# A change to a kernel

A Trainium2 kernel in Tile for eight cores. Each change is traced through the code before it is run; then its result is given, and at the end why.

## The inputs

From the reference program:

~~~python
D_MODEL = 2048
BATCH = 1
SEQ = 256
DEPTH = 1
N_Q_HEADS = 32
N_KV_HEADS = 4
GROUP = N_Q_HEADS // N_KV_HEADS
HEAD_DIM = 64
ATTN_WIDTH = N_Q_HEADS * HEAD_DIM
KV_WIDTH = N_KV_HEADS * HEAD_DIM
WINDOW = 128
BLOCK = 128
NEG_INF = -1e30
N_BUCKETS = 32
MAX_DISTANCE = 128
LRU_WIDTH = D_MODEL
LRU_BLOCKS = 16
LRU_BLOCK_W = LRU_WIDTH // LRU_BLOCKS
CONV_WIDTH = 4
LRU_C = 8.0
D_FF = 4 * D_MODEL
EPS = 1e-6
IN_SPLITS = (LRU_WIDTH, LRU_WIDTH, ATTN_WIDTH, KV_WIDTH, KV_WIDTH, D_MODEL, D_MODEL)
IN_WIDTH = sum(IN_SPLITS)
kernel_name = "hybrid_rglru_swa_sink_sqrelu_adaln"
_drawn_inputs = setup_float32
def setup_float32(seed: int = 0) -> dict:
    key = jax.random.key(0)
    ks = jax.random.split(key, 24)
    f32 = jnp.float32
    L, D = DEPTH, D_MODEL
    def nrm(k, shape, scale):
        return jax.random.normal(k, shape, f32) * scale
    a_c = jax.random.uniform(ks[12], (L, LRU_WIDTH), f32, 0.9, 0.999)
    a0 = a_c ** (1.0 / LRU_C)
    lam = jnp.log(a0) - jnp.log1p(-a0)
    return {
        "x": nrm(ks[0], (BATCH, SEQ, D), 1.0),
        "c": nrm(ks[1], (BATCH, D), 1.0),
        "w_ada": nrm(ks[2], (L, D, 6 * D), 0.5 * D ** -0.5),
        "b_ada": nrm(ks[3], (L, 6 * D), 0.02),
        "norm1_g": 1.0 + nrm(ks[4], (L, D), 0.02),
        "w_in": nrm(ks[5], (L, D, IN_WIDTH), D ** -0.5),
        "conv_w": nrm(ks[6], (L, CONV_WIDTH, LRU_WIDTH), CONV_WIDTH ** -0.5),
        "conv_b": nrm(ks[7], (L, LRU_WIDTH), 0.02),
        "lru_wa": nrm(ks[8], (L, LRU_BLOCKS, LRU_BLOCK_W, LRU_BLOCK_W), LRU_BLOCK_W ** -0.5),
        "lru_ba": nrm(ks[9], (L, LRU_WIDTH), 0.02),
        "lru_wx": nrm(ks[10], (L, LRU_BLOCKS, LRU_BLOCK_W, LRU_BLOCK_W), LRU_BLOCK_W ** -0.5),
        "lru_bx": nrm(ks[11], (L, LRU_WIDTH), 0.02),
        "lru_lambda": lam,
        "w_lru_out": nrm(ks[13], (L, LRU_WIDTH, D), LRU_WIDTH ** -0.5),
        "w_attn_out": nrm(ks[14], (L, ATTN_WIDTH, D), ATTN_WIDTH ** -0.5),
        "attn_sinks": nrm(ks[15], (L, N_Q_HEADS), 1.0),
        "rel_bias": nrm(ks[16], (N_BUCKETS, N_Q_HEADS), 0.5),
        "w_out": nrm(ks[17], (L, D, D), D ** -0.5),
        "norm2_g": 1.0 + nrm(ks[18], (L, D), 0.02),
        "w_ff1": nrm(ks[19], (L, D, D_FF), D ** -0.5),
        "w_ff2": nrm(ks[20], (L, D_FF, D), D_FF ** -0.5),
        "final_g": 1.0 + nrm(ks[21], (D,), 0.02),
    }
def setup_float32(seed=0):
    import zlib
    import numpy as np
    out = dict(_drawn_inputs(seed))
    spreads = {}
    factors = {'norm1_g': 8.0,
     'conv_b': 5.788,
     'lru_wa': 2.769,
     'lru_ba': 44.347,
     'lru_bx': 8.0,
     'attn_sinks': 44.551,
     'rel_bias': 3.551,
     'norm2_g': 16.76,
     'final_g': 7.754}
    for name, (base, spread) in spreads.items():
        noise = np.random.default_rng([zlib.crc32(name.encode()), seed]).standard_normal(out[name].shape)
        drawn = base * np.exp(spread * noise) if base else spread * noise
        out[name] = __import__('jax').numpy.asarray(drawn.astype(out[name].dtype))
    for name, factor in factors.items():
        out[name] = (out[name] * factor).astype(out[name].dtype)
    return out
def setup_inputs():
    return {k: jnp.asarray(v).astype(jnp.bfloat16) for k, v in setup_float32(0).items()}
~~~

## The kernel

This version passes the check below. Parts that the changes do not touch are left out, as marked.

~~~python
import math
import numpy as np
import ml_dtypes
import concourse.bass as bass
from concourse import mybir
BF = mybir.dt.bfloat16
F32 = mybir.dt.float32
AF = mybir.ActivationFunctionType
ALU = mybir.AluOpType
AX = mybir.AxisListType
SH = ("core_a", "core_b", "hbm")
ALL = [list(range(8))]
NEG = -1e30
EPS = 1e-6
def input_shard_spec():
    return {
        "conv_w": (None, None, SH),
        "conv_b": (None, SH),
        "lru_wa": (None, SH, None, None),
        "lru_wx": (None, SH, None, None),
# ... lines 21 to 24 left out
        "w_attn_out": (None, None, SH),
# ... lines 26 to 30 left out
        "w_ff1": (None, None, SH),
        "w_ff2": (None, SH, None),
    }
def _bucket_onehot():
    oh = np.zeros((33, 384), np.float32)
    for m in range(384):
        rel = 255 - m
        if 0 <= rel < 128:
# ... lines 39 to 43 left out
            oh[b, m] = 1.0
        else:
            oh[32, m] = 1.0
    return oh
def kernel(tc, ins, outs):
    nc = tc.nc
    V, S, G, P, Q = nc.vector, nc.scalar, nc.gpsimd, nc.tensor, nc.sync
    bfn = ml_dtypes.bfloat16
    idn_d = nc.inline_tensor(np.eye(128, dtype=np.float32).astype(bfn), name="c_idn")
    jrev_d = nc.inline_tensor(np.eye(128, dtype=np.float32)[::-1].copy().astype(bfn), name="c_jrev")
    oh_d = nc.inline_tensor(_bucket_onehot().astype(bfn), name="c_oh")
    idf_d = nc.inline_tensor(np.eye(128, dtype=np.float32), name="c_idf")
    import contextlib
    es = contextlib.ExitStack()
    with es:
        cst = es.enter_context(tc.sbuf_pool(name="cst", bufs=1))
        wp = es.enter_context(tc.sbuf_pool(name="wp", bufs=12))
        wk = es.enter_context(tc.sbuf_pool(name="wk", bufs=1))
# ... lines 62 to 67 stand in the diff
            V.tensor_tensor(t, y, y, ALU.mult)
            V.tensor_tensor(t, t, x, ALU.mult)
            V.tensor_scalar(t, t, -0.5, 1.5, ALU.mult, ALU.add)
            V.tensor_tensor(y, y, t, ALU.mult)
        def pst(name="mm", dt=F32, n=512):
            return ps.tile([128, n], dt, tag="mm", name=name)
        def pat(name="at", dt=F32, n=512):
            return pa.tile([128, n], dt, tag="at", name=name)
        pid = nc.sync.partition_id()
        col = pid * 256
        kvc = (pid // 2) * 64
        hist = []
        DEPTH = 5
        def wload(out, in_):
            d = Q.dma_start(out=out, in_=in_)
            if len(hist) >= DEPTH:
                tc.add_manual_dep(d.ins, hist[-DEPTH].ins.name, mybir.DependencyInfo(mybir.DependencyClass.Sync, mybir.DependencyReason.DATA), reason="depth")
            hist.append(d)
            return d
        def wtile(name):
# ... lines 88 to 144 stand in the diff
        G.dma_start(out=oh[:], in_=oh_d[:])
        rbx = cst.tile([33, 4], BF, name="rbx")
        V.memset(rbx[32:33, :], NEG)
        G.dma_start(out=rbx[0:32, :], in_=ins["rel_bias"][:, :])
# ... lines 149 to 174 stand in the diff
        ctmp = cst.tile([128, 16], F32, name="ctmp")
        V.scalar_tensor_tensor(ctmp[:], tcv[:], 1.0, par[:, 0:16], ALU.add, ALU.mult)
        V.tensor_scalar(cact[:], ctmp[:], 0.5, None, ALU.mult)
        hb = cst.tile([128, 4], F32, name="hb")
        V.tensor_scalar(hb[:], par[:, 42:46], 0.5, None, ALU.mult)
        ss = cst.tile([128, 2], F32, name="ss")
        rs = cst.tile([128, 2], F32, name="rs")
        rq = cst.tile([128, 2], F32, name="rq")
        rt = cst.tile([128, 2], F32, name="rt")
# ... lines 184 to 216 stand in the diff
        V.tensor_copy(B1[:].rearrange("p (r t) -> p r t", t=2), m1all[:, :, 0:2])
        hT = wk.tile([128, 16, 256], BF, tag="bD", name="hT")
        for k in range(16):
            if k % 3 == 2:
                S.activation(hT[:, k, :], xnT[:, k, :], AF.Identity, bias=B1[:, k:k + 1], scale=G1[:, k:k + 1])
            else:
                V.tensor_scalar(hT[:, k, :], xnT[:, k, :], G1[:, k:k + 1], B1[:, k:k + 1], ALU.mult, ALU.add)
        def proj(w, c0, out_ap):
# ... lines 225 to 306 stand in the diff
        qT = wk.tile([128, 2, 256], BF, name="qT")
# ... lines 308 to 315 stand in the diff
        for st in range(2):
            P.transpose(pv[:, st * 128:(st + 1) * 128], kvT[:, st * 128:(st + 1) * 128], idn[:])
        vd = wk.tile([128, 2, 128], BF, name="vd")
# ... lines 319 to 361 stand in the diff
        for b in range(2):
            V.tensor_tensor(nm[:, b * 4:b * 4 + 4], mx[:, b * 4:b * 4 + 4], snk[:], ALU.max)
        V.tensor_scalar(nm[:], nm[:], -1.0, None, ALU.mult)
        for b in range(2):
            V.tensor_tensor(es_[:, b * 4:b * 4 + 4], nm[:, b * 4:b * 4 + 4], snk[:], ALU.add)
        S.activation(es_[:], es_[:], AF.Exp)
        Pb = wk.tile([128, 4, 128], BF, name="Pb0")
        Pc = wk.tile([128, 4, 256], BF, name="Pb1")
        for h in range(4):
            S.activation(Pb[:, h, :], Ls[0][:, h * 128:(h + 1) * 128], AF.Exp, bias=nm[:, h:h + 1], accum_out=ls[:, h:h + 1])
        for h in range(4):
            S.activation(Pc[:, h, :], Ls[1 + h // 2][:, (h % 2) * 256:(h % 2) * 256 + 256], AF.Exp, bias=nm[:, 4 + h:5 + h], accum_out=ls[:, 4 + h:5 + h])
        V.tensor_tensor(ls[:], ls[:], es_[:], ALU.add)
        V.reciprocal(ls[:], ls[:])
# ... lines 376 to 381 stand in the diff
            for h in range(4):
                src = Pb[:, h, :] if blk == 0 else Pc[:, h, kc * 128:(kc + 1) * 128]
                P.matmul(pt[:, h * 128:(h + 1) * 128], lhsT=src, rhs=dg[:, blk * 4 + h, :], start=True, stop=True)
            pts = wk.tile([128, 512], BF, name="pts%d%d" % (blk, kc))
            if kc == 0:
                V.tensor_copy(pts[:], pt[:])
# ... lines 388 to 393 stand in the diff
            if blk == 0:
                P.matmul(O[:], lhsT=vd[:, 0, :], rhs=PTs[0][:], start=True, stop=True)
            else:
                P.matmul(O[:], lhsT=vd[:, 0, :], rhs=PTs[1][:], start=True, stop=False)
                P.matmul(O[:], lhsT=vd[:, 1, :], rhs=PTs[2][:], start=False, stop=True)
            Ov = O[:].rearrange("p (t u q) -> p t u q", t=2, u=2)
            V.tensor_copy(attT[0:64, :, blk * 128:(blk + 1) * 128], Ov[0:64, :, 0, :])
# ... lines 401 to 527 stand in the diff
            a5 = a5b[:, h]
            for j in range(4):
                wv = w_f2[j][:].rearrange("p (k n) -> p k n", k=8)
                p2 = pst("p2")
# ... lines 532 to 552 stand in the diff
        obb = wk.tile([128, 2, 8, 256], BF, tag="bD", name="obb")
# ... lines 554 to 560 stand in the diff
            V.tensor_tensor(xf[:], xf[:], xmn[:, h, :], ALU.add)
            sq2 = wk.tile([128, 256], BF, name="sq2_%d" % h)
            S.activation(sq2[:], xf[:], AF.Square, accum_out=pay[:, 128:129])
            V.tensor_tensor(pay[:, 0:128].bitcast(BF), xf[:], fgb[:], ALU.mult)
            fr = frb[:, h]
            allgather(fr, pay[:], "e6%d" % h)
            s8 = wk.tile([128, 1], F32, name="s8_%d" % h)
            V.tensor_reduce(s8[:], fr[:, :, 128:129].rearrange("p r o -> p (r o)"), AX.X, ALU.add)
            V.tensor_scalar(s8[:], s8[:], 1.0 / 2048, EPS, ALU.mult, ALU.add)
            s9 = wk.tile([128, 2], F32, name="s9_%d" % h)
            rsqrt(s9[:, 0:1], s8[:], s9[:, 1:2])
            ob = obb[:, h]
            V.tensor_scalar(ob, fr[:, :, 0:128].bitcast(BF), s9[:, 0:1], None, ALU.mult)
            Q.dma_start(out=outs[0][0, h * 128:(h + 1) * 128, :], in_=ob.rearrange("p r d -> p (r d)"))
~~~

## The check

Each version is built for the chip and then run in the instruction-level simulator with its race detector on. The run must end, and the outputs must be finite and agree with the reference within bounds. A version can fail by a data race, a semaphore race, a deadlock, NaN or inf, wrong values, a read of memory that it has not written, or a refusal by the build. The simulator fills memory that was never written with NaN and refuses most reads of bytes that still belong to an earlier tile. Tile gives a tile its slot at its first write; tiles of one tag take their slots in the order in which the code first writes them, while other ready work may be reordered; a deadlock over slots is found when the kernel is built.

## Change 1, to the kernel above

~~~diff
--- before.py
+++ after.py
@@ -62,6 +62,7 @@
         ps = es.enter_context(tc.psum_pool(name="ps", bufs=4))
         pa = es.enter_context(tc.psum_pool(name="pa", bufs=4))
         dr = es.enter_context(tc.tile_pool(name="dr", bufs=1, space=bass.MemoryType.DRAM))
+        es.enter_context(tc.manual_schedule(engines={mybir.EngineType.PE}))
         def rsqrt(y, x, t):
             S.activation(y, x, AF.Sqrt)
             V.reciprocal(y, y)
@@ -88,57 +89,56 @@
             return wp.tile([128, 4096], BF, tag="w", name=name)
         prm = cst.tile([64, 128], BF, name="prm")
         S.dma_start(out=prm[0:16, :], in_=ins["c"][0].rearrange("(k p) -> k p", p=128))
+        idn = cst.tile([128, 128], BF, name="idn")
+        S.dma_start(out=idn[:], in_=idn_d[:])
         x_sb = wk.tile([128, 2, 2048], BF, tag="bA", name="x_sb")
         for st in range(2):
             for hf in range(2):
                 wload(x_sb[:, st, hf * 1024:(hf + 1) * 1024], ins["x"][0, st * 128:(st + 1) * 128, hf * 1024:(hf + 1) * 1024])
-        idn = cst.tile([128, 128], BF, name="idn")
-        S.dma_start(out=idn[:], in_=idn_d[:])
-        lamt = cst.tile([128, 2], BF, name="lamt")
         S.dma_start(out=prm[16:32, :], in_=ins["norm1_g"][0].rearrange("(k p) -> k p", p=128))
-        G.dma_start(out=prm[32:40, :], in_=ins["conv_w"][0].rearrange("w (t p) -> (w t) p", p=128))
-        G.dma_start(out=prm[40:42, :], in_=ins["conv_b"][0].rearrange("(t p) -> t p", p=128))
+        S.dma_start(out=prm[32:40, :], in_=ins["conv_w"][0].rearrange("w (t p) -> (w t) p", p=128))
+        S.dma_start(out=prm[40:42, :], in_=ins["conv_b"][0].rearrange("(t p) -> t p", p=128))
         G.dma_start(out=prm[42:44, :], in_=ins["lru_ba"][0].rearrange("(t p) -> t p", p=128))
         G.dma_start(out=prm[44:46, :], in_=ins["lru_bx"][0].rearrange("(t p) -> t p", p=128))
         G.dma_start(out=prm[46:48, :], in_=ins["lru_lambda"][0].rearrange("(t p) -> t p", p=128))
         G.dma_start(out=prm[48:50, :], in_=ins["norm2_g"][0].rearrange("(t p) -> t p", p=128))
-        for sg in range(6):
-            Q.dma_start(out=prm[50 + 2 * sg:52 + 2 * sg, :], in_=ins["b_ada"][0, bass.ds(col + sg * 2048, 256)].rearrange("(t p) -> t p", p=128))
+        def kpn(ap, k):
+            return ap.rearrange("(k p) n -> p k n", p=128)
         def ada_load(sg, name):
             t = wtile(name)
-            src = ins["w_ada"][0].rearrange("(k p) n -> p k n", p=128)
+            src = kpn(ins["w_ada"][0], 16)
             for q in range(4):
                 wload(t[:].rearrange("p (k n) -> p k n", k=16)[:, q * 4:q * 4 + 4, :], src[:, q * 4:q * 4 + 4, bass.ds(col + sg * 2048, 256)])
             return t
-        def win_load(c0, name, n=256, dyn=None):
+        def win_load(c0, name):
             t = wtile(name)
-            src = ins["w_in"][0].rearrange("(k p) n -> p k n", p=128)
+            src = kpn(ins["w_in"][0], 16)
             for q in range(4):
                 wload(t[:].rearrange("p (k n) -> p k n", k=16)[:, q * 4:q * 4 + 4, :], src[:, q * 4:q * 4 + 4, bass.ds(col + c0, 256)])
             return t
         def sq_load(nm):
             t = wtile(nm)
-            src = ins[nm][0].rearrange("(k p) n -> p k n", p=128)
+            src = kpn(ins[nm][0], 16)
             for q in range(4):
                 wload(t[:].rearrange("p (k n) -> p k n", k=16)[:, q * 4:q * 4 + 4, :], src[:, q * 4:q * 4 + 4, :])
             return t
         w_sh1 = ada_load(0, "w_sh1")
+        for t in range(2):
+            Q.dma_start(out=prm[50 + 6 * t:56 + 6 * t, :], in_=ins["b_ada"][0].rearrange("(g c) -> g c", g=6)[:, bass.ds(col + t * 128, 128)])
         w_sc1 = ada_load(1, "w_sc1")
-        w_lx = win_load(0, "w_lx")
         w_kv = wtile("w_kv")
         kvv = w_kv[:, 0:2048].rearrange("p (k n) -> p k n", k=16)
-        srck = ins["w_in"][0].rearrange("(k p) n -> p k n", p=128)
+        srck = kpn(ins["w_in"][0], 16)
         for q in range(2):
             wload(kvv[:, q * 8:q * 8 + 8, 0:64], srck[:, q * 8:q * 8 + 8, bass.ds(kvc + 6144, 64)])
             wload(kvv[:, q * 8:q * 8 + 8, 64:128], srck[:, q * 8:q * 8 + 8, bass.ds(kvc + 6400, 64)])
         w_q = win_load(4096, "w_q")
+        xs = wk.tile([128, 2, 256], BF, name="xs")
+        Q.dma_start(out=xs[:], in_=ins["x"][0].rearrange("(t p) d -> p t d", p=128)[:, :, bass.ds(col, 256)])
+        w_lx = win_load(0, "w_lx")
         w_gt = win_load(2048, "w_gt")
         w_ga = win_load(6656, "w_ga")
         w_gb = win_load(8704, "w_gb")
-        wa = cst.tile([128, 2, 128], BF, name="wa")
-        wx = cst.tile([128, 2, 128], BF, name="wx")
-        G.dma_start(out=wa[:], in_=ins["lru_wa"][0].rearrange("b i j -> i b j"))
-        G.dma_start(out=wx[:], in_=ins["lru_wx"][0].rearrange("b i j -> i b j"))
         jrev = cst.tile([128, 128], BF, name="jrev")
         G.dma_start(out=jrev[:], in_=jrev_d[:])
         oh = cst.tile([33, 384], BF, name="oh")
@@ -149,26 +149,26 @@
         rows = cst.tile([1, 256 + 4], BF, name="rows")
         G.dma_start(out=rows[0:1, 0:256], in_=ins["final_g"][:].unsqueeze(0))
         G.dma_start(out=rows[0:1, 256:260], in_=ins["attn_sinks"][:, :])
-        g2row = cst.tile([1, 256], BF, name="g2row")
-        Q.dma_start(out=g2row[:], in_=ins["b_ada"][0:1, bass.ds(col + 5 * 2048, 256)])
+        wa = cst.tile([128, 2, 128], BF, name="wa")
+        wx = cst.tile([128, 2, 128], BF, name="wx")
+        S.dma_start(out=wa[:], in_=ins["lru_wa"][0].rearrange("b i j -> i b j"))
+        S.dma_start(out=wx[:], in_=ins["lru_wx"][0].rearrange("b i j -> i b j"))
         idf = cst.tile([128, 128], F32, name="idf")
-        G.dma_start(out=idf[:], in_=idf_d[:])
-        xs = wk.tile([128, 2, 256], BF, name="xs")
-        Q.dma_start(out=xs[:], in_=ins["x"][0].rearrange("(t p) d -> p t d", p=128)[:, :, bass.ds(col, 256)])
+        S.dma_start(out=idf[:], in_=idf_d[:])
         ones_r = cst.tile([1, 128], BF, name="ones_r")
         V.memset(ones_r[:], 1.0)
         ones_c = cst.tile([128, 1], BF, name="ones_c")
         V.memset(ones_c[:], 1.0)
-        ones8 = cst.tile([8, 128], F32, name="ones8")
-        V.memset(ones8[:], 1.0)
+        ones_f = cst.tile([128, 128], F32, name="ones_f")
+        V.memset(ones_f[:], 1.0)
+        xp = wk.tile([128, 2, 260], BF, name="xp")
+        V.memset(xp[:, :, 0:3], 0.0)
+        kd = wk.tile([128, 2, 256], BF, name="kd")
+        V.memset(kd[:], 0.0)
         pp = pat("pp", BF, 1024)
         P.transpose(pp[:, 0:62], prm[0:62, :], idn[0:62, 0:62])
         par = cst.tile([128, 64], F32, name="par")
         V.tensor_copy(par[:, 0:62], pp[:, 0:62])
-        sp = cst.tile([128, 2], F32, name="sp")
-        hc = cst.tile([128, 2], F32, name="hc")
-        S.activation(sp[:], par[:, 46:48], AF.Softplus, scale=-1.0)
-        V.tensor_scalar(hc[:], sp[:], -4.0, None, ALU.mult)
         tcv = cst.tile([128, 16], F32, name="tcv")
         S.activation(tcv[:], par[:, 0:16], AF.Tanh, scale=0.5)
         cact = cst.tile([128, 16], BF, name="cact")
@@ -184,33 +184,63 @@
         xn = wk.tile([128, 2, 2048], BF, tag="bB", name="xn")
         S.activation(xn[:, 0, :], x_sb[:, 0, :], AF.Square, accum_out=ss[:, 0:1])
         V.scalar_tensor_tensor(xn[:, 1, :], x_sb[:, 1, :], 1.0, x_sb[:, 1, :], ALU.mult, ALU.mult, accum_out=ss[:, 1:2])
+        V.tensor_scalar(rs[:], ss[:], 1.0 / 2048, EPS, ALU.mult, ALU.add)
+        rsqrt(rq[:], rs[:], rt[:])
         xnT = wk.tile([128, 16, 256], BF, tag="bC", name="xnT")
         for st in range(2):
-            V.tensor_scalar(rs[:, st:st + 1], ss[:, st:st + 1], 1.0 / 2048, EPS, ALU.mult, ALU.add)
-            rsqrt(rq[:, st:st + 1], rs[:, st:st + 1], rt[:, st:st + 1])
             V.tensor_scalar(xn[:, st, :], x_sb[:, st, :], rq[:, st:st + 1], None, ALU.mult)
-            for hf in range(2):
+        sp = cst.tile([128, 2], F32, name="sp")
+        hc = cst.tile([128, 2], F32, name="hc")
+        S.activation(sp[:], par[:, 46:48], AF.Softplus, scale=-1.0)
+        V.tensor_scalar(hc[:], sp[:], -4.0, None, ALU.mult)
+        for hf in range(2):
+            for st in range(2):
                 pt = pst("xt", BF, 1024)
                 for j in range(8):
                     k = hf * 8 + j
                     P.transpose(pt[:, j * 128:(j + 1) * 128], xn[:, st, k * 128:(k + 1) * 128], idn[:])
-                eng = V.tensor_copy if hf == 0 else S.copy
+                eng = V.tensor_copy if st == 0 else S.copy
                 eng(xnT[:, hf * 8:hf * 8 + 8, st * 128:(st + 1) * 128], pt[:].rearrange("p (k s) -> p k s", k=8))
-        def ada_gemv(t, out_ps, c0, first, last):
+        def ada_gemv(t, out_ps, c0):
             w = t[:].rearrange("p (k n) -> p k n", k=16)
             for j in range(2):
                 for k in range(16):
                     P.matmul(out_ps[:, c0 + j:c0 + j + 1], lhsT=w[:, k, j * 128:(j + 1) * 128], rhs=cact[:, k:k + 1], start=(k == 0), stop=(k == 15))
+        def allgather(dst, src, stream, pat_="R p f -> S p R f"):
+            with tc.collective(replica_groups=ALL, shared_outs=[dst], sems=1, stream=stream) as cc:
+                (recv,) = cc.sems
+                cc.remote_dma_broadcast_einops(dst, src, remote_sem=recv, repeat=pat_)
+                cc.wait_inc(recv, 16, acquire=[dst])
         pm = pat("pm")
-        ada_gemv(w_sh1, pm, 0, True, False)
-        ada_gemv(w_sc1, pm, 2, False, True)
+        ada_gemv(w_sh1, pm, 0)
+        ada_gemv(w_sc1, pm, 2)
         md1 = cst.tile([128, 4], F32, name="md1")
-        V.tensor_tensor(md1[:], pm[:, 0:4], par[:, 50:54], ALU.add)
+        bav = par[:, 50:62].rearrange("p (t g) -> p g t", t=2)
+        V.tensor_tensor(md1[:].rearrange("p (g t) -> p g t", t=2), pm[:, 0:4].rearrange("p (g t) -> p g t", t=2), bav[:, 0:2, :], ALU.add)
         m1all = cst.tile([128, 8, 4], F32, name="m1all")
-        with tc.collective(replica_groups=ALL, shared_outs=[m1all[:]], sems=1, stream="e1") as cc:
-            (recv,) = cc.sems
-            cc.remote_dma_broadcast_einops(m1all[:], md1[:], remote_sem=recv, repeat="R p f -> S p R f")
-            cc.wait_inc(recv, 16, acquire=[m1all[:]])
+        allgather(m1all[:], md1[:], "e1")
+        prb = pat("prb")
+        P.matmul(prb[0:4, 0:384], lhsT=rbx[:], rhs=oh[:], start=True, stop=True)
+        rev = cst.tile([4, 384], BF, name="rev")
+        V.tensor_copy(rev[:], prb[0:4, 0:384])
+        rev_d = dr.tile([4, 384], BF, name="rev_d")
+        S.dma_start(out=rev_d[:], in_=rev[:])
+        band = cst.tile([128, 4, 256], BF, name="band")
+        rap = rev_d[:]
+        S.dma_start(out=band[:], in_=bass.AP(rap.tensor, rap.offset, [[1, 128], [384, 4], [1, 256]]))
+        prw = pat("prw")
+        P.matmul(prw[:, 0:260], lhsT=ones_r[:], rhs=rows[:], start=True, stop=True)
+        fgb = cst.tile([128, 256], F32, name="fgb")
+        V.tensor_copy(fgb[:], prw[:, 0:256])
+        snk = cst.tile([128, 4], F32, name="snk")
+        V.tensor_copy(snk[:], prw[:, 256:260])
+        diag = cst.tile([128, 8, 128], BF, name="diag")
+        for w in range(4):
+            for t in range(2):
+                V.tensor_scalar(diag[:, w * 2 + t, :], idn[:], par[:, 32 + w * 2 + t:33 + w * 2 + t], None, ALU.mult)
+        sel = cst.tile([128, 128], BF, name="sel")
+        V.tensor_copy(sel[:, 0:64], idn[:, 0:64])
+        V.tensor_copy(sel[:, 64:128], idn[:, 0:64])
         G1 = cst.tile([128, 16], F32, name="G1")
         B1 = cst.tile([128, 16], F32, name="B1")
         V.scalar_tensor_tensor(G1[:].rearrange("p (r t) -> p r t", t=2), m1all[:, :, 2:4], 1.0, par[:, 16:32].rearrange("p (r t) -> p r t", t=2), ALU.add, ALU.mult)
@@ -225,82 +255,11 @@
             wv = w[:].rearrange("p (k n) -> p k n", k=16)
             for k in range(16):
                 P.matmul(out_ap, lhsT=wv[:, k, c0:c0 + 128], rhs=hT[:, k, :], start=(k == 0), stop=(k == 15))
-        diag = cst.tile([128, 8, 128], BF, name="diag")
-        for w in range(4):
-            for t in range(2):
-                V.tensor_scalar(diag[:, w * 2 + t, :], idn[:], par[:, 32 + w * 2 + t:33 + w * 2 + t], None, ALU.mult)
-        sel = cst.tile([128, 128], BF, name="sel")
-        V.tensor_copy(sel[:, 0:64], idn[:, 0:64])
-        V.tensor_copy(sel[:, 64:128], idn[:, 0:64])
-        prb = pat("prb")
-        P.matmul(prb[0:4, 0:384], lhsT=rbx[:], rhs=oh[:], start=True, stop=True)
-        rev = cst.tile([4, 384], BF, name="rev")
-        V.tensor_copy(rev[:], prb[0:4, 0:384])
-        rev_d = dr.tile([4, 384], BF, name="rev_d")
-        G.dma_start(out=rev_d[:], in_=rev[:])
-        band = cst.tile([128, 4, 256], BF, name="band")
-        rap = rev_d[:]
-        G.dma_start(out=band[:], in_=bass.AP(rap.tensor, rap.offset, [[1, 128], [384, 4], [1, 256]]))
-        prw = pat("prw")
-        P.matmul(prw[:, 0:260], lhsT=ones_r[:], rhs=rows[:], start=True, stop=True)
-        fgb = cst.tile([128, 256], F32, name="fgb")
-        V.tensor_copy(fgb[:], prw[:, 0:256])
-        snk = cst.tile([128, 4], F32, name="snk")
-        V.tensor_copy(snk[:], prw[:, 256:260])
-        pxs = pat("pxs", BF, 1024)
-        for t in range(2):
-            for st in range(2):
-                P.transpose(pxs[:, t * 256 + st * 128:t * 256 + st * 128 + 128], xs[:, st, t * 128:(t + 1) * 128], idn[:])
-        xT = wk.tile([128, 2, 256], BF, name="xT")
-        V.tensor_copy(xT[:], pxs[:, 0:512].rearrange("p (t s) -> p t s", t=2))
-        cb = wk.tile([128, 16, 128], BF, name="cb")
-        G.tensor_copy(cb[:], cact[:].unsqueeze(2).to_broadcast([128, 16, 128]))
-        xp = wk.tile([128, 2, 260], BF, name="xp")
-        V.memset(xp[:, :, 0:3], 0.0)
-        plx = pst("plx")
-        for t in range(2):
-            proj(w_lx, t * 128, plx[:, t * 256:(t + 1) * 256])
-        S.copy(xp[:, :, 3:259], plx[:].rearrange("p (t s) -> p t s", t=2))
-        pxc = pst("pxc")
-        for t in range(2):
-            for w in range(4):
-                P.matmul(pxc[:, t * 256:(t + 1) * 256], lhsT=diag[:, w * 2 + t, :], rhs=xp[:, t, w:w + 256], start=(w == 0), stop=(w == 3))
-        xcb = wk.tile([128, 2, 256], BF, name="xcb")
-        for t in range(2):
-            S.activation(xcb[:, t, :], pxc[:, t * 256:(t + 1) * 256], AF.Identity, bias=par[:, 40 + t:41 + t])
         pkv = pst("pkv")
         for k in range(16):
             P.matmul(pkv[:, 0:256], lhsT=kvv[:, k, :], rhs=hT[:, k, :], start=(k == 0), stop=(k == 15))
         kvT = wk.tile([128, 256], BF, name="kvT")
         V.tensor_copy(kvT[:], pkv[:, 0:256])
-        pr = pat("pr")
-        pi = pat("pi")
-        for t in range(2):
-            P.matmul(pr[:, t * 256:(t + 1) * 256], lhsT=wa[:, t, :], rhs=xcb[:, t, :], start=True, stop=True)
-            P.matmul(pi[:, t * 256:(t + 1) * 256], lhsT=wx[:, t, :], rhs=xcb[:, t, :], start=True, stop=True)
-        tr = wk.tile([128, 2, 256], F32, tag="f1", name="tr")
-        ti = wk.tile([128, 2, 256], F32, name="ti")
-        aa = wk.tile([128, 2, 256], F32, name="aa")
-        th = wk.tile([128, 2, 256], F32, tag="f2", name="th")
-        for t in range(2):
-            S.activation(tr[:, t, :], pr[:, t * 256:(t + 1) * 256], AF.Tanh, bias=hb[:, t:t + 1], scale=0.5)
-            S.activation(ti[:, t, :], pi[:, t * 256:(t + 1) * 256], AF.Tanh, bias=hb[:, 2 + t:3 + t], scale=0.5)
-        for t in range(2):
-            S.activation(aa[:, t, :], tr[:, t, :], AF.Exp, bias=hc[:, t:t + 1], scale=hc[:, t:t + 1])
-            S.activation(th[:, t, :], tr[:, t, :], AF.Tanh, bias=hc[:, t:t + 1], scale=hc[:, t:t + 1])
-        mu = wk.tile([128, 2, 256], F32, tag="f3", name="mu")
-        V.tensor_tensor(mu[:], aa[:], aa[:], ALU.mult)
-        V.scalar_tensor_tensor(mu[:], mu[:], 1.0, th[:], ALU.add, ALU.mult)
-        V.tensor_scalar(mu[:], mu[:], -0.25, 0.0, ALU.mult, ALU.max)
-        S.activation(mu[:], mu[:], AF.Sqrt)
-        V.memset(mu[:, :, 0:1], 0.5)
-        uu = wk.tile([128, 2, 256], F32, tag="f4", name="uu")
-        for t in range(2):
-            V.scalar_tensor_tensor(uu[:, t, :], pxc[:, t * 256:(t + 1) * 256], par[:, 40 + t:41 + t], mu[:, t, :], ALU.add, ALU.mult)
-        V.scalar_tensor_tensor(uu[:], ti[:], 1.0, uu[:], ALU.add, ALU.mult)
-        hs = wk.tile([128, 2, 256], F32, name="hs")
-        for t in range(2):
-            V.tensor_tensor_scan(hs[:, t, :], aa[:, t, :], uu[:, t, :], 0.0, ALU.mult, ALU.add)
         pq = pst("pq")
         for t in range(2):
             proj(w_q, t * 128, pq[:, t * 256:(t + 1) * 256])
@@ -308,8 +267,6 @@
         S.activation(qT[:], pq[:].rearrange("p (t s) -> p t s", t=2), AF.Copy, scale=0.125)
         pkd = pat("pkd")
         P.matmul(pkd[:, 0:256], lhsT=sel[:], rhs=kvT[:], start=True, stop=True)
-        kd = wk.tile([128, 2, 256], BF, name="kd")
-        G.memset(kd[:], 0.0)
         V.tensor_copy(kd[0:64, 0, :], pkd[0:64, 0:256])
         V.tensor_copy(kd[64:128, 1, :], pkd[64:128, 0:256])
         pv = pat("pv", BF, 1024)
@@ -319,43 +276,30 @@
         pvv = pv[:, 0:256].rearrange("p (t d) -> p t d", t=2)
         V.tensor_copy(vd[:, :, 0:64], pvv[:, :, 64:128])
         V.tensor_copy(vd[:, :, 64:128], pvv[:, :, 64:128])
-        pgt = pst("pgt")
-        for t in range(2):
-            proj(w_gt, t * 128, pgt[:, t * 256:(t + 1) * 256])
-        gx = wk.tile([128, 512], F32, name="gx")
-        gw = wk.tile([128, 512], F32, name="gw")
-        S.activation(gx[:], pgt[:], AF.Square)
-        V.tensor_scalar(gw[:], gx[:], 0.044715, 1.0, ALU.mult, ALU.add)
-        V.tensor_tensor(gw[:], gw[:], pgt[:], ALU.mult)
-        S.activation(gw[:], gw[:], AF.Tanh, scale=0.7978845608028654)
-        V.scalar_tensor_tensor(gx[:], gw[:], 1.0, pgt[:], ALU.add, ALU.mult)
-        recg = wk.tile([128, 2, 256], BF, name="recg")
-        V.scalar_tensor_tensor(recg[:].rearrange("p t s -> p (t s)"), gx[:], 0.5, hs[:].rearrange("p t s -> p (t s)"), ALU.mult, ALU.mult)
-        recA = wk.tile([128, 8, 512], BF, tag="bB", name="recA")
-        def allgather(dst, src, stream, pat_="R p f -> S p R f"):
-            with tc.collective(replica_groups=ALL, shared_outs=[dst], sems=1, stream=stream) as cc:
-                (recv,) = cc.sems
-                cc.remote_dma_broadcast_einops(dst, src, remote_sem=recv, repeat=pat_)
-                cc.wait_inc(recv, 16, acquire=[dst])
-        allgather(recA[:], recg[:].rearrange("p t s -> p (t s)"), "e2a")
+        plx = pst("plx")
+        for t in range(2):
+            proj(w_lx, t * 128, plx[:, t * 256:(t + 1) * 256])
+        S.copy(xp[:, :, 3:259], plx[:].rearrange("p (t s) -> p t s", t=2))
         mx = wk.tile([128, 8], F32, name="mx")
         Ls = []
         for blk, hp in ((0, 0), (1, 0), (1, 1)):
             L = pat("L")
-            if blk == 0:
-                for h in range(4):
-                    o = L[:, h * 128:(h + 1) * 128]
-                    P.matmul(o, lhsT=qT[:, h // 2, 0:128], rhs=kd[:, h % 2, 0:128], start=True, stop=False)
-                    P.matmul(o, lhsT=jrev[:], rhs=band[:, h, 128:256], start=False, stop=True)
-                V.tensor_reduce(mx[:, 0:4], L[:].rearrange("p (h k) -> p h k", h=4), AX.X, ALU.max)
-            else:
-                for i in range(2):
-                    h = hp * 2 + i
-                    o = L[:, i * 256:(i + 1) * 256]
-                    P.matmul(o, lhsT=qT[:, h // 2, 128:256], rhs=kd[:, h % 2, 0:256], start=True, stop=False)
-                    P.matmul(o, lhsT=jrev[:], rhs=band[:, h, 0:256], start=False, stop=True)
-                V.tensor_reduce(mx[:, 4 + hp * 2:6 + hp * 2], L[:].rearrange("p (h k) -> p h k", h=2), AX.X, ALU.max)
+            n = 4 if blk == 0 else 2
+            w = 512 // n
+            for i in range(n):
+                h = hp * 2 + i
+                o = L[:, i * w:(i + 1) * w]
+                P.matmul(o, lhsT=qT[:, h // 2, blk * 128:blk * 128 + 128], rhs=kd[:, h % 2, 0:w], start=True, stop=False)
+                P.matmul(o, lhsT=jrev[:], rhs=band[:, h, 256 - w:256], start=False, stop=True)
+            V.tensor_reduce(mx[:, blk * 4 + hp * 2:blk * 4 + hp * 2 + n], L[:].rearrange("p (h k) -> p h k", h=n), AX.X, ALU.max)
             Ls.append(L)
+        pxc = pst("pxc")
+        for t in range(2):
+            for w in range(4):
+                P.matmul(pxc[:, t * 256:(t + 1) * 256], lhsT=diag[:, w * 2 + t, :], rhs=xp[:, t, w:w + 256], start=(w == 0), stop=(w == 3))
+        xcb = wk.tile([128, 2, 256], BF, name="xcb")
+        for t in range(2):
+            S.activation(xcb[:, t, :], pxc[:, t * 256:(t + 1) * 256], AF.Identity, bias=par[:, 40 + t:41 + t])
         nm = wk.tile([128, 8], F32, name="nm")
         es_ = wk.tile([128, 8], F32, name="es_")
         ls = wk.tile([128, 8], F32, name="ls")
@@ -376,6 +320,40 @@
         dg = wk.tile([128, 8, 128], BF, name="dg")
         for i in range(8):
             V.tensor_scalar(dg[:, i, :], idn[:], ls[:, i:i + 1], None, ALU.mult)
+        pgt = pst("pgt")
+        proj(w_gt, 0, pgt[:, 0:256])
+        pr = pat("pr")
+        pi = pat("pi")
+        for t in range(2):
+            P.matmul(pr[:, t * 256:(t + 1) * 256], lhsT=wa[:, t, :], rhs=xcb[:, t, :], start=True, stop=True)
+            P.matmul(pi[:, t * 256:(t + 1) * 256], lhsT=wx[:, t, :], rhs=xcb[:, t, :], start=True, stop=True)
+        proj(w_gt, 128, pgt[:, 256:512])
+        tr = wk.tile([128, 2, 256], F32, tag="f1", name="tr")
+        ti = wk.tile([128, 2, 256], F32, name="ti")
+        aa = wk.tile([128, 2, 256], F32, name="aa")
+        th = wk.tile([128, 2, 256], F32, tag="f2", name="th")
+        for t in range(2):
+            S.activation(tr[:, t, :], pr[:, t * 256:(t + 1) * 256], AF.Tanh, bias=hb[:, t:t + 1], scale=0.5)
+        for t in range(2):
+            S.activation(aa[:, t, :], tr[:, t, :], AF.Exp, bias=hc[:, t:t + 1], scale=hc[:, t:t + 1])
+            S.activation(th[:, t, :], tr[:, t, :], AF.Tanh, bias=hc[:, t:t + 1], scale=hc[:, t:t + 1])
+        for t in range(2):
+            S.activation(ti[:, t, :], pi[:, t * 256:(t + 1) * 256], AF.Tanh, bias=hb[:, 2 + t:3 + t], scale=0.5)
+        mu = wk.tile([128, 2, 256], F32, tag="f3", name="mu")
+        V.tensor_tensor(mu[:], aa[:], aa[:], ALU.mult)
+        V.scalar_tensor_tensor(mu[:], mu[:], 1.0, th[:], ALU.add, ALU.mult)
+        V.tensor_scalar(mu[:], mu[:], -0.25, 0.0, ALU.mult, ALU.max)
+        S.activation(mu[:], mu[:], AF.Sqrt)
+        V.memset(mu[:, :, 0:1], 0.5)
+        ix = wk.tile([128, 2, 256], F32, name="ix")
+        uu = wk.tile([128, 2, 256], F32, tag="f4", name="uu")
+        for t in range(2):
+            V.tensor_scalar(ix[:, t, :], pxc[:, t * 256:(t + 1) * 256], par[:, 40 + t:41 + t], None, ALU.add)
+        V.scalar_tensor_tensor(ix[:], ti[:], 1.0, ix[:], ALU.add, ALU.mult)
+        V.tensor_tensor(uu[:], ix[:], mu[:], ALU.mult)
+        hs = wk.tile([128, 2, 256], F32, name="hs")
+        for t in range(2):
+            V.tensor_tensor_scan(hs[:, t, :], aa[:, t, :], uu[:, t, :], 0.0, ALU.mult, ALU.add)
         PTs = []
         for blk, kc in ((0, 0), (1, 0), (1, 1)):
             pt = pat("PT")
@@ -388,6 +366,8 @@
             else:
                 S.copy(pts[:], pt[:])
             PTs.append(pts)
+        pga = pst("pga")
+        proj(w_ga, 0, pga[:, 0:256])
         attT = wk.tile([128, 2, 256], BF, name="attT")
         for blk in range(2):
             O = pat("O")
@@ -401,127 +381,147 @@
             S.copy(attT[64:128, :, blk * 128:(blk + 1) * 128], Ov[64:128, :, 1, :])
         attA = wk.tile([128, 8, 512], BF, tag="bA", name="attA")
         allgather(attA[:], attT[:].rearrange("p t s -> p (t s)"), "e2b")
-        tg = []
-        for nm_, w in (("tga", w_ga), ("tgb", w_gb)):
-            pg = pst(nm_ + "p")
-            for t in range(2):
-                proj(w, t * 128, pg[:, t * 256:(t + 1) * 256])
-            g = wk.tile([128, 2, 256], F32, tag="f1" if nm_ == "tga" else "f2", name=nm_)
-            S.activation(g[:].rearrange("p t s -> p (t s)"), pg[:], AF.Tanh, scale=0.5)
-            tg.append(g)
+        gx = wk.tile([128, 512], F32, name="gx")
+        gw = wk.tile([128, 512], F32, name="gw")
+        S.activation(gx[:], pgt[:], AF.Square)
+        V.tensor_scalar(gw[:], gx[:], 0.044715, 1.0, ALU.mult, ALU.add)
+        V.tensor_tensor(gw[:], gw[:], pgt[:], ALU.mult)
+        S.activation(gw[:], gw[:], AF.Tanh, scale=0.7978845608028654)
+        V.scalar_tensor_tensor(gx[:], gw[:], 1.0, pgt[:], ALU.add, ALU.mult)
+        recg = wk.tile([128, 2, 256], BF, name="recg")
+        V.scalar_tensor_tensor(recg[:].rearrange("p t s -> p (t s)"), gx[:], 0.5, hs[:].rearrange("p t s -> p (t s)"), ALU.mult, ALU.mult)
+        recA = wk.tile([128, 8, 512], BF, tag="bB", name="recA")
+        allgather(recA[:], recg[:].rearrange("p t s -> p (t s)"), "e2a")
+        proj(w_ga, 128, pga[:, 256:512])
+        tga = wk.tile([128, 2, 256], F32, tag="f1", name="tga")
+        S.activation(tga[:].rearrange("p t s -> p (t s)"), pga[:], AF.Tanh, scale=0.5)
+        pgb = pst("pgb")
+        for t in range(2):
+            proj(w_gb, t * 128, pgb[:, t * 256:(t + 1) * 256])
+        tgb = wk.tile([128, 2, 256], F32, tag="f2", name="tgb")
+        S.activation(tgb[:].rearrange("p t s -> p (t s)"), pgb[:], AF.Tanh, scale=0.5)
+        pxs = pat("pxs", BF, 1024)
+        for t in range(2):
+            for st in range(2):
+                P.transpose(pxs[:, t * 256 + st * 128:t * 256 + st * 128 + 128], xs[:, st, t * 128:(t + 1) * 128], idn[:])
+        xT = wk.tile([128, 2, 256], BF, name="xT")
+        V.tensor_copy(xT[:], pxs[:, 0:512].rearrange("p (t s) -> p t s", t=2))
+        w_yb = sq_load("w_attn_out")
         w_ya = sq_load("w_lru_out")
-        w_yb = sq_load("w_attn_out")
         w_g1 = ada_load(2, "w_g1")
         w_sh2 = ada_load(3, "w_sh2")
         w_sc2 = ada_load(4, "w_sc2")
         w_o = sq_load("w_out")
-        pm2 = pat("pm2")
-        ada_gemv(w_g1, pm2, 0, True, False)
-        ada_gemv(w_sh2, pm2, 2, False, False)
-        ada_gemv(w_sc2, pm2, 4, False, True)
-        md2 = cst.tile([128, 6], F32, name="md2")
-        V.tensor_tensor(md2[:], pm2[:, 0:6], par[:, 54:60], ALU.add)
-        g1h = cst.tile([128, 2], F32, name="g1h")
-        V.tensor_scalar(g1h[:], md2[:, 0:2], 0.5, None, ALU.mult)
-        G2 = cst.tile([128, 2], F32, name="G2")
-        V.scalar_tensor_tensor(G2[:], md2[:, 4:6], 1.0, par[:, 48:50], ALU.add, ALU.mult)
-        mR = []
-        mrb = wk.tile([128, 2, 8, 256], BF, tag="bC", name="mrb")
-        for h in range(2):
-            py = pst("py")
-            for t in range(2):
-                for br, (w, A) in enumerate(((w_ya, recA), (w_yb, attA))):
-                    wv = w[:].rearrange("p (k n) -> p k n", k=16)
-                    for k in range(16):
-                        c0 = (k % 2) * 256 + h * 128
-                        P.matmul(py[:, br * 256 + t * 128:br * 256 + t * 128 + 128], lhsT=wv[:, k, t * 128:(t + 1) * 128], rhs=A[:, k // 2, c0:c0 + 128], start=(k == 0), stop=(k == 15))
-            m1 = wk.tile([128, 2, 128], F32, name="m1_%d" % h)
-            m2 = wk.tile([128, 2, 128], F32, name="m2_%d" % h)
-            ms = wk.tile([128, 2, 128], BF, name="ms_%d" % h)
-            pyv = py[:].rearrange("p (b t s) -> p b t s", b=2, t=2)
-            V.scalar_tensor_tensor(m1[:], tg[0][:, :, h * 128:(h + 1) * 128], 1.0, pyv[:, 0], ALU.add, ALU.mult)
-            V.scalar_tensor_tensor(m2[:], tg[1][:, :, h * 128:(h + 1) * 128], 1.0, pyv[:, 1], ALU.add, ALU.mult)
-            V.tensor_tensor(ms[:], m1[:], m2[:], ALU.add)
-            mr = mrb[:, h]
-            allgather(mr, ms[:].rearrange("p t s -> p (t s)"), "e3%d" % h)
-            mR.append(mr)
         w_f1 = []
         for j in range(4):
             t = wtile("w_f1_%d" % j)
-            src = ins["w_ff1"][0].rearrange("(k p) n -> p k n", p=128)
+            src = kpn(ins["w_ff1"][0], 16)
             for q in range(4):
                 wload(t[:].rearrange("p (k n) -> p k n", k=16)[:, q * 4:q * 4 + 4, :], src[:, q * 4:q * 4 + 4, j * 256:(j + 1) * 256])
             w_f1.append(t)
         w_f2 = []
         for j in range(4):
             t = wtile("w_f2_%d" % j)
-            src = ins["w_ff2"][0].rearrange("(k p) n -> p k n", p=128)
+            src = kpn(ins["w_ff2"][0], 8)
             for q in range(4):
                 wload(t[:].rearrange("p (k n) -> p k n", k=8)[:, q * 2:q * 2 + 2, :], src[:, q * 2:q * 2 + 2, j * 512:(j + 1) * 512])
             w_f2.append(t)
         w_g2 = ada_load(5, "w_g2")
+        def ymm(w, A, out, t, h):
+            wv = w[:].rearrange("p (k n) -> p k n", k=16)
+            for k in range(16):
+                c0 = (k % 2) * 256 + h * 128
+                P.matmul(out[:, t * 128:(t + 1) * 128], lhsT=wv[:, k, t * 128:(t + 1) * 128], rhs=A[:, k // 2, c0:c0 + 128], start=(k == 0), stop=(k == 15))
+        m2 = wk.tile([128, 2, 256], F32, name="m2")
+        m1 = wk.tile([128, 2, 256], F32, name="m1")
+        for h in range(2):
+            sl = slice(h * 128, (h + 1) * 128)
+            pyb = pst("pyb")
+            for t in range(2):
+                ymm(w_yb, attA, pyb, t, h)
+            V.scalar_tensor_tensor(m2[:, :, sl], tgb[:, :, sl], 1.0, pyb[:, 0:256].rearrange("p (t s) -> p t s", t=2), ALU.add, ALU.mult)
+        mrb = wk.tile([128, 2, 8, 256], BF, tag="bC", name="mrb")
+        for h in range(2):
+            sl = slice(h * 128, (h + 1) * 128)
+            pya = pst("pya")
+            for t in range(2):
+                ymm(w_ya, recA, pya, t, h)
+            ms = wk.tile([128, 2, 128], BF, name="ms_%d" % h)
+            V.scalar_tensor_tensor(m1[:, :, sl], tga[:, :, sl], 1.0, pya[:, 0:256].rearrange("p (t s) -> p t s", t=2), ALU.add, ALU.mult)
+            V.tensor_tensor(ms[:], m1[:, :, sl], m2[:, :, sl], ALU.add)
+            allgather(mrb[:, h], ms[:].rearrange("p t s -> p (t s)"), "e3%d" % h)
+        pm2 = pat("pm2")
+        ada_gemv(w_g1, pm2, 0)
+        ada_gemv(w_sh2, pm2, 2)
+        ada_gemv(w_sc2, pm2, 4)
+        md2 = cst.tile([128, 6], F32, name="md2")
+        V.tensor_tensor(md2[:].rearrange("p (g t) -> p g t", t=2), pm2[:, 0:6].rearrange("p (g t) -> p g t", t=2), bav[:, 2:5, :], ALU.add)
+        g1h = cst.tile([128, 2], F32, name="g1h")
+        V.tensor_scalar(g1h[:], md2[:, 0:2], 0.5, None, ALU.mult)
+        G2 = cst.tile([128, 2], F32, name="G2")
+        V.scalar_tensor_tensor(G2[:], md2[:, 4:6], 1.0, par[:, 48:50], ALU.add, ALU.mult)
         wov = w_o[:].rearrange("p (k n) -> p k n", k=16)
         xm = wk.tile([128, 2, 256], F32, tag="f3", name="xm")
-        XR, SR = [], []
-        xrb = wk.tile([128, 8 * 514], BF, tag="bD", name="xrb")
-        for h in range(2):
-            W = 128 + h
+        xrb = wk.tile([128, 2, 8, 130], F32, tag="bD", name="xrb")
+        xrv = xrb[:].bitcast(BF)
+        XG = []
+        for h in range(2):
+            xg = wk.tile([128, 130], F32, name="xg_%d" % h)
+            XG.append(xg)
+            V.tensor_copy(xg[:, 0:129].bitcast(BF).rearrange("p (t s) -> p t s", t=2)[:, :, 128:129], md2[:, 2:4].unsqueeze(2))
+        for h in range(2):
             po = pst("po")
             for t in range(2):
                 for k in range(16):
-                    P.matmul(po[:, t * 128:(t + 1) * 128], lhsT=wov[:, k, t * 128:(t + 1) * 128], rhs=mR[h][:, k // 2, (k % 2) * 128:(k % 2) * 128 + 128], start=(k == 0), stop=(k == 15))
-            xg = wk.tile([128, 2, W], BF, name="xg_%d" % h)
+                    P.matmul(po[:, t * 128:(t + 1) * 128], lhsT=wov[:, k, t * 128:(t + 1) * 128], rhs=mrb[:, h, k // 2, (k % 2) * 128:(k % 2) * 128 + 128], start=(k == 0), stop=(k == 15))
+            xg = XG[h]
+            xgv = xg[:, 0:129].bitcast(BF)
             sq = wk.tile([128, 2, 128], BF, name="sq_%d" % h)
             sl = slice(h * 128, (h + 1) * 128)
-            if h == 1:
-                V.tensor_copy(xg[:, :, 128:129], md2[:, 2:4].unsqueeze(2))
             for t in range(2):
                 V.scalar_tensor_tensor(xm[:, t, sl], po[:, t * 128:(t + 1) * 128], g1h[:, t:t + 1], xT[:, t, sl], ALU.mult, ALU.add)
-                V.tensor_scalar(xg[:, t, 0:128], xm[:, t, sl], G2[:, t:t + 1], None, ALU.mult)
-            xr = xrb[:, h * 2048:h * 2048 + 16 * W].rearrange("p (r f) -> p r f", r=8)
-            allgather(xr, xg[:].rearrange("p t s -> p (t s)"), "e4%d" % h)
-            XR.append(xr)
             S.activation(sq[:], xm[:, :, sl], AF.Square)
+            for t in range(2):
+                V.tensor_scalar(xgv[:, t * 129:t * 129 + 128], xm[:, t, sl], G2[:, t:t + 1], None, ALU.mult)
             pq_ = pat("pss")
             for t in range(2):
-                P.matmul(pq_[0:1, 0:128], lhsT=ones_c[:], rhs=sq[:, t, :], start=(t == 0), stop=(t == 1))
-            st_ = wk.tile([1, 128], F32, name="st_%d" % h)
-            V.tensor_copy(st_[:], pq_[0:1, 0:128])
-            sr = wk.tile([8, 128], F32, name="sr_%d" % h)
-            allgather(sr[:], st_[:], "e4s%d" % h, "R p f -> S (R p) f")
-            SR.append(sr)
-        r2 = wk.tile([128, 256], F32, name="r2")
-        rw = wk.tile([128, 256], F32, name="rw")
-        for h in range(2):
-            pr2 = pat("pr2")
-            P.matmul(pr2[:, 0:128], lhsT=ones8[:], rhs=SR[h][:], start=True, stop=True)
-            V.tensor_scalar(r2[:, h * 128:(h + 1) * 128], pr2[:, 0:128], 1.0 / 2048, EPS, ALU.mult, ALU.add)
-        rx = wk.tile([128, 256], F32, name="rx")
-        rsqrt(rx[:], r2[:], rw[:])
-        r2 = rx
+                P.matmul(pq_[:, 0:1], lhsT=sq[:, t, :], rhs=ones_c[:], start=(t == 0), stop=(t == 1))
+            V.tensor_copy(xg[:, 129:130], pq_[:, 0:1])
+            allgather(xrb[:, h], xg[:], "e4%d" % h)
         xmn = wk.tile([128, 2, 256], F32, tag="f4", name="xmn")
         for st in range(2):
             pn = pat("pn")
             for t in range(2):
                 P.transpose(pn[:, t * 128:(t + 1) * 128], xm[:, t, st * 128:(st + 1) * 128], idf[:])
-            V.tensor_copy(xmn[:, st, :], pn[:, 0:256])
+            S.copy(xmn[:, st, :], pn[:, 0:256])
         ffT = wk.tile([128, 8, 256], BF, name="ffT")
-        for f in range(8):
-            wv = w_f1[f // 2][:].rearrange("p (k n) -> p k n", k=16)
-            c0 = (f % 2) * 128
-            pf = pst("pf")
-            for h in range(2):
-                W = 128 + h
+        shc = wk.tile([128, 8], F32, name="shc")
+        for h in range(2):
+            sl = slice(h * 128, (h + 1) * 128)
+            s2 = wk.tile([128, 4], F32, name="s2_%d" % h)
+            V.tensor_reduce(s2[:, 0:1], xrb[:, h, :, 129:130].rearrange("p r o -> p (r o)"), AX.X, ALU.add)
+            V.tensor_scalar(s2[:, 0:1], s2[:, 0:1], 1.0 / 2048, EPS, ALU.mult, ALU.add)
+            rsqrt(s2[:, 1:2], s2[:, 0:1], s2[:, 2:3])
+            dr2 = wk.tile([128, 128], F32, name="dr2_%d" % h)
+            V.tensor_scalar(dr2[:], idf[:], s2[:, 1:2], None, ALU.mult)
+            r2 = wk.tile([128, 128], F32, name="r2_%d" % h)
+            for f in range(8):
+                wv = w_f1[f // 2][:].rearrange("p (k n) -> p k n", k=16)
+                c0 = (f % 2) * 128
+                pf = pst("pf")
+                W = 129 - h
                 for k in range(16):
-                    P.matmul(pf[:, h * 128:h * 128 + W], lhsT=wv[:, k, c0:c0 + 128], rhs=XR[h][:, k // 2, (k % 2) * W:(k % 2) * W + W], start=(k == 0), stop=(k == 15))
-            z = wk.tile([128, 256], F32, name="z%d" % (f % 3))
-            shc = wk.tile([128, 1], F32, name="shc%d" % (f % 3))
-            V.tensor_copy(shc[:], pf[:, 256:257])
-            V.tensor_tensor(z[:], pf[:, 0:256], r2[:], ALU.mult)
-            S.activation(z[:], z[:], AF.Relu, bias=shc[:])
-            S.activation(ffT[:, f, :], z[:], AF.Square)
-        g2v = w_g2[:].rearrange("p (k n) -> p k n", k=16)
-        R5 = []
+                    P.matmul(pf[:, 0:W], lhsT=wv[:, k, c0:c0 + 128], rhs=xrv[:, h, k // 2, (k % 2) * 129:(k % 2) * 129 + W], start=(k == 0), stop=(k == 15))
+                if f == 0:
+                    pr2 = pat("pr2")
+                    P.matmul(pr2[:, 0:128], lhsT=ones_f[:], rhs=dr2[:], start=True, stop=True)
+                    S.copy(r2[:], pr2[:, 0:128])
+                z = wk.tile([128, 128], F32, name="z%d" % (f % 3))
+                if h == 0:
+                    V.tensor_copy(shc[:, f:f + 1], pf[:, 128:129])
+                V.tensor_tensor(z[:], pf[:, 0:128], r2[:], ALU.mult)
+                V.tensor_scalar(z[:], z[:], shc[:, f:f + 1], 0.0, ALU.add, ALU.max)
+                S.activation(ffT[:, f, sl], z[:], AF.Square)
         a5b = wk.tile([128, 2, 8, 256], BF, tag="bA", name="a5b")
         r5b = wk.tile([128, 2, 8, 256], BF, tag="bB", name="r5b")
         for h in range(2):
@@ -532,21 +532,23 @@
                 for f in range(8):
                     P.matmul(p2[:], lhsT=ffT[:, f, h * 128:(h + 1) * 128], rhs=wv[:, f, :], start=(f == 0), stop=(f == 7))
                 o = a5[:, 2 * j:2 * j + 2, :].rearrange("p a b -> p (a b)")
-                if j % 2:
-                    V.tensor_copy(o, p2[:])
-                else:
-                    S.copy(o, p2[:])
+                V.tensor_copy(o[:, 0:256], p2[:, 0:256])
+                S.copy(o[:, 256:512], p2[:, 256:512])
             r5 = r5b[:, h]
             with tc.collective(replica_groups=ALL, shared_outs=[r5], sems=1, stream="e5%d" % h) as cc:
                 (recv,) = cc.sems
                 cc.remote_dma_broadcast_einops(r5, a5, remote_sem=recv, rearrange="R P S F -> S P R F")
                 cc.wait_inc(recv, 16, acquire=[r5])
-            R5.append(r5)
             if h == 0:
+                pm3 = pat("pm3")
+                ada_gemv(w_g2, pm3, 0)
+                md3 = cst.tile([128, 2], F32, name="md3")
+                V.tensor_tensor(md3[:], pm3[:, 0:2], bav[:, 5, :], ALU.add)
+                dg2 = wk.tile([128, 2, 128], F32, name="dg2")
+                for t in range(2):
+                    V.tensor_scalar(dg2[:, t, :], idf[:], md3[:, t:t + 1], None, ALU.mult)
                 pg2 = pat("pg2")
-                for k in range(16):
-                    P.matmul(pg2[:, 0:256], lhsT=cb[:, k, :], rhs=g2v[:, k, :], start=(k == 0), stop=False)
-                P.matmul(pg2[:, 0:256], lhsT=ones_r[:], rhs=g2row[:], start=False, stop=True)
+                P.matmul(pg2[:, 0:256], lhsT=ones_f[:], rhs=dg2[:].rearrange("p t s -> p (t s)"), start=True, stop=True)
                 g2b = wk.tile([128, 256], F32, name="g2b")
                 V.tensor_copy(g2b[:], pg2[:, 0:256])
         frb = wk.tile([128, 2, 8, 129], F32, tag="bC", name="frb")
@@ -554,7 +556,7 @@
         for h in range(2):
             px = pat("px")
             for r in range(8):
-                P.matmul(px[:, 0:256], lhsT=idn[:], rhs=R5[h][:, r, :], start=(r == 0), stop=(r == 7))
+                P.matmul(px[:, 0:256], lhsT=idn[:], rhs=r5b[:, h, r, :], start=(r == 0), stop=(r == 7))
             xf = wk.tile([128, 256], F32, name="xf_%d" % h)
             pay = wk.tile([128, 129], F32, name="pay_%d" % h)
             V.tensor_tensor(xf[:], px[:, 0:256], g2b[:], ALU.mult)
~~~

### Trace

**Step 1, hunks in order.**
- Pools: `tc.manual_schedule(engines={mybir.EngineType.PE})` is entered, so TensorE keeps written order.
- Norm 1: one `rsqrt` for both columns; transposes loop `hf` then `st`; `allgather` is defined earlier; `md1` reads through `bav`; `rev_d` and `band` use the scalar queue.
- Attention and LRU: projections reordered, the logits loop merged, `ix` added, `pgt` and `pga` split in two, e2b placed before e2a.
- Output side: all late loads come first; `pyb` and `pya` split; `xrb` becomes F32 [128,2,8,130] carrying squares; `e4s` goes; the FF1 loop runs per `h`.

**Step 2, weight slots under fixed PE order.** Can a load wait for a matmul that stands behind its own consumer? The 12 slots take `w_sh1, w_sc1, w_kv, w_q, w_lx, w_gt, w_ga, w_gb, w_yb, w_ya, w_g1, w_sh2`. The 13th, `w_sc2`, can take `w_sh1`'s slot, free after the first `ada_gemv`. `w_o` follows `w_sc1`; `w_f1_0..3` follow `w_kv, w_q, w_lx, w_gt`; `w_f2_0..3` follow `w_ga, w_gb, w_yb, w_ya`; `w_g2`, the 23rd, follows `w_g1`. PE consumes `w_yb`, then `w_ya`, then `w_g1, w_sh2, w_sc2`, then `w_o`. Every release precedes the use of its successor. `hist[-DEPTH]` points only backwards. No cycle appears.

**Step 3, PSUM `mm`, four banks.** Four `xt`, then `pkv, pq, plx, pxc, pgt, pga, pgb`. `pxc` stays until `ix`, `pgt` until the product into `gx`, `pga` until `tga`. At `pga` the live tiles are at most `pxc, pgt, pga`. `pgb` takes a bank left by `pkv`, `pq` or `plx`. `ix` needs only `pxc` and `par`, so `pxc` frees without later PE work. In FF1, `pf` for f=0 waits for `r2`, which needs `pr2`; `pr2` is issued right after f=0, before f=1. Four `pf` tiles therefore never block it.

**Step 4, PSUM `at`, four banks.** `pp, pm, prb, prw` fill four. `pkd, pv` and three `L` follow released ones. With three `L` live, `pr` gets the fourth and `pi` waits for an `L`. Does releasing an `L` need `pr`? `Pb` and `Pc` read `nm`, which comes from `mx` and `snk`, all from earlier matmuls. So `pi` proceeds, and the three `PT` tiles follow once `dg` exists. This closes at `S.activation(Pb[:, h, :], Ls[0]...`.

**Step 5, bias layout.** `rearrange("(g c) -> g c", g=6)[:, bass.ds(col + t * 128, 128)]` writes rows `50+6t+g`. Then `bav = par[:, 50:62].rearrange("p (t g) -> p g t", t=2)` reads column `50+6t+g`. `pm` columns are `2g+t`, so `md1` matches groups 0 and 1, `md2` groups 2 to 4, and `md3` group 5. All 62 transposed rows are written: 0–15, 16–31, 32–49, 50–61.

**Step 6, logits loop.** Block 0: n=4, w=128, `qT[:, h//2, 0:128]`, `band[:, h, 128:256]`, `mx[:, 0:4]`. Block 1, hp=0: n=2, w=256, q at 128, `band[:, h, 0:256]`, `mx[:, 4:6]`; hp=1 gives `mx[:, 6:8]`. All as before. The band's highest element is 127+1152+255=1534, inside 1536. `S.dma_start(out=band[:]` reads DRAM just written from the same queue, and queue order would not be enough: the Trainium skill's DMA page says two DMAs through the same engine are not ordered for a read of written bytes. `rap.tensor` names the tile `rev_d`, so the wait rests on Tile's dependency for that tile.

**Step 7, split accumulation.** `proj(w_gt, 0, ...)` closes its group before `proj(w_gt, 128, ...)` starts in the same bank. The second `first_mm` clears bits, not data, by the Trainium skill's PSUM page, and nothing accumulates onto the first half again. `pga` likewise. The interleaved `pr` and `pi` groups are single matmuls.

**Step 8, new payload.** `xg[:, 0:129].bitcast(BF)` has 258 elements: t=0 fills 0–127, the shift 128; t=1 fills 129–256, the shift 257. Column 129 gets `pq_[:, 0:1]`. All 130 words are written for both `h`, since `XG` is filled by the early loop. Is column 129 indexed by token? `lhsT=sq[:, t, :]` puts tokens on output partitions, and N=1 with `ones_c` sums features. After the gather, `xrb[:, h, :, 129:130]` over eight ranks gives 2048 features per token. `xrv` is [128,2,8,260]; the last read at h=0 is 129+129=258, at h=1 it is 129+128=257. Each shift column is read at h=0, and `shc[:, f:f+1]` persists to h=1.

**Step 9, broadcasts.** `dr2` is diagonal with the token scale; ones transposed times it gives the scale of column n on every partition, so `r2` fits `pf[:, 0:128]`. `dg2` does the same for `md3`, giving feature `t*128+p`. Operands are F32 on both sides, output at most 256 columns.

**Step 10, shared tags.** `bA`: `x_sb`, `attA`, `a5b`. `bB`: `xn`, `recA`, `r5b`. `bC`: `xnT`, `mrb`, `frb`. `bD`: `hT`, `xrb` (8320 bytes), `obb`. The last readers are, respectively, the `xn` scaling and `pyb`; transposes and `pya`; `hT` creation and `po`; `proj(w_gb)` and `pf`. Each precedes its successor. `f1` to `f4` hold `tr/tga`, `th/tgb`, `mu/xm`, `uu/xmn`, also in order. Growth is a few KiB and one bD row of 8320 bytes; no space issue.

**Step 11, engine pairs and removed names.** `V.tensor_copy(o[:, 0:256], ...)` and `S.copy(o[:, 256:512], ...)` read one bank from two engines, which the Trainium skill's PSUM page calls a collision if simultaneous. Both access the one tile `p2`, whose same-bank accesses Tile serializes. No vector instruction takes two PSUM inputs: `md1`, `m1`, `m2`, `md3` each take one. `cb`, `g2row`, `ones8`, `SR`, `mR`, `tg`, `R5` have no reader left. The removed `e4s` collective takes its own wait with it.

**Step 12, collectives.** e2b now precedes e2a in every core's program. `attT` needs nothing from `recA`, and `recg` needs nothing from `attA`. `pyb` waits for e2b only and `pya` for e2a. No cross-core cycle shows.

**Step 13, forecast.** No fault survives. The riskiest new access is `xrv[:, h, k // 2, (k % 2) * 129:...]`, closed by `allgather(xrb[:, h], xg[:], "e4%d" % h)` over fully written payloads. The residual doubt is slot handling under the manual PE order, where every traced release runs forward. The version is expected to pass.

Verdict before the run: it passes the check (chance of passing: 80 in 100).

### Result

The version passed the check.

## Why change 1 passed

A near version read memory that it had not written, or went out of bounds:

~~~text
concourse.bass_interp.WorkerFailure: Worker process crashed during simulation: 1 (exit code 1), 2 (exit code 1), 3 (exit code 1), 4 (exit code 1), 5 (exit code 1), 6 (exit code 1), 7 (exit code 1), 8 (exit code 1)
Worker 1 raised ValueError: prm_115: access pattern [[256, 6], [1, 256]] at element offset 6400, with 2-byte elements, spans bytes [0, 512) of each partition, counted from the tensor's first byte there, but the tensor's bytes there are [0, 256). On trn2 a run past the end does not wrap into the next partition: it lands on whatever is allocated after the tensor in the same one. Keep the access inside the tensor, or allocate one tensor that covers the whole range
[cut]
~~~

From that version to this one (the hunks that bear on the fault; 5 others are left out):

~~~diff
--- before.py
+++ after.py
@@ -124,5 +124,6 @@
             return t
         w_sh1 = ada_load(0, "w_sh1")
-        Q.dma_start(out=prm[50:62, :].rearrange("(g t) p -> g t p", t=2), in_=ins["b_ada"][0].rearrange("(g c) -> g c", g=6)[:, bass.ds(col, 256)].rearrange("g (t p) -> g t p", p=128))
+        for t in range(2):
+            Q.dma_start(out=prm[50 + 6 * t:56 + 6 * t, :], in_=ins["b_ada"][0].rearrange("(g c) -> g c", g=6)[:, bass.ds(col + t * 128, 128)])
         w_sc1 = ada_load(1, "w_sc1")
         w_kv = wtile("w_kv")
@@ -215,5 +216,6 @@
         ada_gemv(w_sc1, pm, 2)
         md1 = cst.tile([128, 4], F32, name="md1")
-        V.tensor_tensor(md1[:], pm[:, 0:4], par[:, 50:54], ALU.add)
+        bav = par[:, 50:62].rearrange("p (t g) -> p g t", t=2)
+        V.tensor_tensor(md1[:].rearrange("p (g t) -> p g t", t=2), pm[:, 0:4].rearrange("p (g t) -> p g t", t=2), bav[:, 0:2, :], ALU.add)
         m1all = cst.tile([128, 8, 4], F32, name="m1all")
         allgather(m1all[:], md1[:], "e1")
@@ -454,5 +456,5 @@
         ada_gemv(w_sc2, pm2, 4)
         md2 = cst.tile([128, 6], F32, name="md2")
-        V.tensor_tensor(md2[:], pm2[:, 0:6], par[:, 54:60], ALU.add)
+        V.tensor_tensor(md2[:].rearrange("p (g t) -> p g t", t=2), pm2[:, 0:6].rearrange("p (g t) -> p g t", t=2), bav[:, 2:5, :], ALU.add)
         g1h = cst.tile([128, 2], F32, name="g1h")
         V.tensor_scalar(g1h[:], md2[:, 0:2], 0.5, None, ALU.mult)
@@ -540,5 +544,5 @@
                 ada_gemv(w_g2, pm3, 0)
                 md3 = cst.tile([128, 2], F32, name="md3")
-                V.tensor_tensor(md3[:], pm3[:, 0:2], par[:, 60:62], ALU.add)
+                V.tensor_tensor(md3[:], pm3[:, 0:2], bav[:, 5, :], ALU.add)
                 dg2 = wk.tile([128, 2, 128], F32, name="dg2")
                 for t in range(2):
~~~

The place that could most easily have broken is the load of `b_ada` into `prm`. The rule comes from the Trainium skill's SBUF page: an operand's partitions come from dim 0 alone, and its DMA page says the same of an SBUF-side pattern. The message applies it.

The near version wrote `prm[50:62, :].rearrange("(g t) p -> g t p", t=2)`. `prm` has 128 BF elements, or 256 bytes, per partition. Row 50 starts at 50·128 = 6400, the offset in the message. Dim 0 steps two rows, [256, 6], and `t p` becomes one run [1, 256] of 512 bytes, twice the row.

The passing version writes `prm[50 + 6 * t:56 + 6 * t, :]` for t = 0 and 1. Each DMA covers six consecutive partitions (50 to 55, then 56 to 61) with one 128-element run, so the partition step sits in dim 0.

That changes the order from g-major to t-major. `bav = par[:, 50:62].rearrange("p (t g) -> p g t", t=2)` restores it: column 50 + 6t + g meets `pm` column 2g + t (in `pm2` and `pm3`, g counts from 2 and from 5). `md1`, `md2` and `md3` all read `bav` (groups 0 to 1, 2 to 4, and 5), so no bias is swapped. Nothing was run on a chip; there the pages say the overrun lands in bytes after the tensor.

The trace in hindsight. The forecast was right. Step 5 decided it for the lines at issue: its rows `50+6t+g` and the groups of `md1`, `md2`, `md3` recount correctly. It did not ask whether the destination keeps its partition step in dim 0, and step 13 ranked the `xrv` read as riskiest instead.

Step 10 is false in "Growth is a few KiB": `ix`, `dg2`, the two `dr2` tiles and the two `r2_` tiles add 5120 bytes, while `cb`, the old `r2`, `rw`, `rx`, `g2row`, the `st_` and `sr_` tiles and halved `z` tiles remove 11264. The named tiles shrink by 6144 bytes, and the `bD` slot grows only from 8224 to 8320.

Step 8 calls 258 and 257 the last reads of `xrv`; they are the slices' exclusive ends, and the last elements read are 257 and 256.

Steps 6 and 11 rest on Tile's ordering for `rev_d` and `p2`; the pass shows no race there in the simulator.

To carry over. When several parameter rows are packed by one DMA into an SBUF tile, check that the destination's only partition step is dim 0 and that each run fits the row; if the rows are then reordered, check every reader's column map.
